# A change to a kernel

A Trainium2 kernel in raw Bass. Each change is traced through the code before it is run; then its result is given, and at the end why.

## The inputs

From the reference program:

~~~python
D_MODEL = 1024
BATCH = 1
SEQ = 2048
DEPTH = 1
DEC_BATCH = 8
DEC_SEQ = 8
PAST_LEN = 2048
PAGE_SIZE = 128
HEAD_DIM = 64
HEADS_PER_GROUP = D_MODEL // 128
ATTN_GROUPS = ((128, 1), (512, 4), (2048, 16))
N_GROUPS = 3
ATTN_HEADS = N_GROUPS * HEADS_PER_GROUP
ATTN_QKV_WIDTH = ATTN_HEADS * HEAD_DIM
ATTN_WIDTH = HEADS_PER_GROUP * HEAD_DIM
ROPE_DIM = HEAD_DIM // 4
ROPE_THETA = 500000.0
BAND_BLOCK = 128
GLA_HEADS = 4
GLA_DK = D_MODEL // 16
GLA_DV = D_MODEL // 8
GLA_KEY_WIDTH = GLA_HEADS * GLA_DK
GLA_VAL_WIDTH = GLA_HEADS * GLA_DV
GLA_GATE_RANK = 16
GLA_TAU = 16.0
GLA_CHUNK = 64
NORM_EPS = 1e-6
IN_WIDTH = 3 * ATTN_QKV_WIDTH + ATTN_WIDTH + 2 * GLA_KEY_WIDTH + 2 * GLA_VAL_WIDTH + GLA_GATE_RANK + 2 * D_MODEL
kernel_name = "dilated_window_gla_hybrid_step"
_drawn_inputs = setup_inputs
def setup_inputs(seed: int = 0) -> dict:
    key = jax.random.key(seed)
    ks = jax.random.split(key, 16)
    f32 = jnp.float32
    w_lens = [min(w, PAST_LEN) for w, _ in ATTN_GROUPS]
    return {
        'x_prompt': jax.random.normal(ks[0], (BATCH, SEQ, D_MODEL), f32),
        'x_sample': jax.random.normal(ks[1], (DEC_BATCH, DEC_SEQ, D_MODEL), f32),
        'cache_kv_w128': jax.random.normal(ks[2], (DEPTH, DEC_BATCH, w_lens[0], 2, HEADS_PER_GROUP, HEAD_DIM), f32),
        'cache_kv_w512': jax.random.normal(ks[3], (DEPTH, DEC_BATCH, w_lens[1], 2, HEADS_PER_GROUP, HEAD_DIM), f32),
        'cache_kv_w2048': jax.random.normal(ks[4], (DEPTH, DEC_BATCH, w_lens[2], 2, HEADS_PER_GROUP, HEAD_DIM), f32),
        'state_gla': jax.random.normal(ks[5], (DEPTH, DEC_BATCH, GLA_HEADS, GLA_DK, GLA_DV), f32),
        'ln_w': 1.0 + 0.01 * jax.random.normal(ks[6], (DEPTH, D_MODEL), f32),
        'w_in': jax.random.normal(ks[7], (DEPTH, D_MODEL, IN_WIDTH), f32) * D_MODEL ** -0.5,
        'w_gla_a2': jax.random.normal(ks[8], (DEPTH, GLA_GATE_RANK, GLA_KEY_WIDTH), f32) * GLA_GATE_RANK ** -0.5,
        'b_gla_a': 0.1 * jax.random.normal(ks[9], (DEPTH, GLA_KEY_WIDTH), f32),
        'gla_norm_w': 1.0 + 0.01 * jax.random.normal(ks[10], (DEPTH, GLA_DV), f32),
        'w_attn_out': jax.random.normal(ks[11], (DEPTH, ATTN_WIDTH, D_MODEL), f32) * ATTN_WIDTH ** -0.5,
        'w_gla_out': jax.random.normal(ks[12], (DEPTH, GLA_VAL_WIDTH, D_MODEL), f32) * GLA_VAL_WIDTH ** -0.5,
        'w_out': jax.random.normal(ks[13], (DEPTH, D_MODEL, D_MODEL), f32) * D_MODEL ** -0.5,
        'final_norm_w': 1.0 + 0.01 * jax.random.normal(ks[14], (D_MODEL,), f32),
    }
def setup_inputs(seed=0):
    import zlib
    import numpy as np
    out = dict(_drawn_inputs(seed))
    spreads = {}
    factors = {'cache_kv_w128': 3.84,
     'cache_kv_w512': 3.854,
     'cache_kv_w2048': 3.788,
     'ln_w': 3.761,
     'gla_norm_w': 8.0,
     'final_norm_w': 5.743}
    for name, (base, spread) in spreads.items():
        noise = np.random.default_rng([zlib.crc32(name.encode()), seed]).standard_normal(out[name].shape)
        drawn = base * np.exp(spread * noise) if base else spread * noise
        out[name] = __import__('jax').numpy.asarray(drawn.astype(out[name].dtype))
    for name, factor in factors.items():
        out[name] = (out[name] * factor).astype(out[name].dtype)
    return out
~~~

## The kernel

This version passes the check below. Parts that the changes do not touch are left out, as marked.

~~~python
from collections import namedtuple
from contextlib import ExitStack
import concourse.bass as bass
from concourse import mybir
F32 = mybir.dt.float32
F32R = mybir.dt.float32r
U32 = mybir.dt.uint32
ALU = mybir.AluOpType
ACT = mybir.ActivationFunctionType
AX_X = mybir.AxisListType.X
ds = bass.ds
D = 1024
SEQ = 2048
DB, T = 8, 8
NS = DB * T
TOK = SEQ + NS
P = 128
KC = D // P
NT = SEQ // P
CH = 512
HD = 64
NH = 8
# ... lines 23 to 25 left out
RANK = 16
# ... lines 27 to 33 left out
WINDOWS = (128, 512, 2048)
# ... lines 35 to 38 left out
TS_W = CH + RANK
# ... lines 40 to 42 left out
    def sb(name, shape, dt=F32):
        return st.enter_context(nc.sbuf_tensor(name, shape, dt))
# ... lines 45 to 55 left out
class Chain:
    def __init__(self, eng, done, at):
        self.eng, self.done, self.at, self.links = eng, done, at, 0
    def __call__(self, instruction):
        instruction.then_inc(self.done, 1)
        self.links += 1
        self.eng.wait_ge(self.done, self.at + self.links)
# ... lines 63 to 71 left out
def cached(A, g, b, kv):
    dil, _ = GROUPS[g]
    cache = A[f"cache_kv_w{WINDOWS[g]}"]
    src = cache[0, ds(b, 1), :, kv, :, :].rearrange("b (l r) h e -> l (b r) (h e)", r=dil)
# ... lines 76 to 80 left out
HTOK = TPH * P
# ... lines 82 to 84 left out
W_RING, RAW_RING, STAGES, ACCS, X_RING, CQ_RING, CK_RING, IDLE = 12, 4, 4, 2, 3, 3, 3, (6, 2)
# ... lines 86 to 105 left out
GH, GK, GV_W = 4, 64, 128
CHUNK = 64
TAU = 16.0
NP = GH // 2
GBLK = CH // P
# ... lines 111 to 113 left out
def plan_attention(begin):
    tasks, first_q = [], []
    def add(g, res, block, prev, queries, half):
        tasks.append(Task(g, res, block, prev, queries, half))
# ... lines 118 to 131 left out
    units, at = [], 0
    for i, x in enumerate(tasks):
        if not x.queries:
            continue
        start = {(0, 1): 33, (0, 0): 60, (1, 2): begin + 29, (1, 1): begin + 53, (1, 0): begin + 77}[x.half, x.g]
        at = max(at, 2 * start)
        for c in range(4):
            units.append(Unit(len(units), i, c, at))
            at += 2 * (c % 2)
    return tasks, units
# ... lines 142 to 151 stand in the diff
    slots, turns = plan_slots()
    NSLOT = len(slots)
    FIRST_ROPE = next(x.s for x in slots if x.chunk < N_ROPED)
    roped_chunk = lambda x: x.chunk < N_ROPED
# ... lines 156 to 174 left out
    for n in range(1, len(heavy)):
        before = heavy[n - 1]
        slack = heavy[n].first - 1 - before.last
        for k in range(KC):
            at = min(before.first + 1 + k, before.last) if k < 4 else before.last + min(k - 4, slack)
# ... lines 180 to 185 left out
    NORM = list(range(TPH)) + [NT] + list(range(TPH, NT))
# ... lines 187 to 189 left out
    items = [(DB, g, 0, t) for g in range(3) for t in range(T)] + \
# ... lines 191 to 197 left out
    tasks, units = plan_attention(begin)
# ... lines 199 to 205 left out
    is_near = lambda x: not tasks[x.i].prev
    q_of = {(x.i, x.c): x.q for x in units}
    last_unit = lambda i: units[u0[i] + 3]
    turn_qk_at, pending = {}, []
    for i, x in enumerate(tasks):
        pending.append((i, 1))
        if not x.queries:
            continue
        pending.append((i, 0))
        last = q_of[i, 0] - 2
        where = [last - 2, last] if len(pending) == 2 else [last - 2, last - 1, last]
        assert not any(at in turn_qk_at for at in where)
        turn_qk_at.update(zip(where, pending))
        pending = []
    for i in u0:
        at = q_of[i, 3] + 5
        assert at not in turn_qk_at
        turn_qk_at[at] = (i, 2)
    tqk_no = {turn_qk_at[at]: n + 1 for n, at in enumerate(sorted(turn_qk_at))}
    turned_first = {what: [sum(1 for i, a in tqk_no if a == kind and tqk_no[i, a] < n) for kind in range(3)]
# ... lines 226 to 232 stand in the diff
    last_of = [max(x.u for x in units if tasks[x.i].half == half) for half in range(2)]
    tasks_by = [len([i for i in u0 if tasks[i].half <= half]) for half in range(2)]
    def stored_by(chunk, half):
        return next(turn.last for turn in turns if turn.half == half and turn.chunk == chunk)
    st, sb, pb, sem = scope(nc)
    with st:
# ... lines 239 to 255 left out
        wr = sb("b_wr", [P, KC, 2 * RANK], F32R)
        wr_raw = sb("b_wr_raw", [P, KC, RANK])
# ... lines 258 to 265 left out
            pT = c_sb("c_pT", [P, 2, 4, P])
# ... lines 267 to 279 left out
        keep = sb("d_keep", [P, CH])
        decay = sb("d_decay", [P, NP, CH // CHUNK])
        gqk = sb("d_gqk", [P, 2, 2, NP, P])
# ... lines 283 to 294 stand in the diff
        p_t = pb("c_p_t", [P, 4, P])
        p_o = pb("c_p_o", [P, 4, P])
        pt_st, _, pt_pb, _ = scope(nc)
        with pt_st:
            pt = pt_pb("a_pt", [P, 2, CH])
# ... lines 300 to 325 left out
        g_const, g_cleared = sem("d_const_in"), sem("d_cleared")
        glr_in, state_moved = sem("d_glr_in"), sem("d_state_moved")
        gqk_in, gv_in = [sem("d_gqk_in0"), sem("d_gqk_in1")], [sem("d_gv_in0"), sem("d_gv_in1")]
        gate_step, scaled_g = sem("d_gate_step"), sem("d_scaled")
        kd_done, kd_evacd, att_done, att_masked = sem("d_kd_done"), sem("d_kd_evacd"), sem("d_att_done"), sem("d_att_masked")
        u_done, inter_done, st_done = sem("d_u_done"), sem("d_inter_done"), sem("d_st_done")
        go_done, go_evacd, squared = sem("d_go_done"), sem("d_go_evacd"), sem("d_squared")
# ... lines 333 to 344 left out
        def recurrence_over(eng, half):
# ... lines 346 to 349 left out
            eng.wait_ge(state_moved, 16 * GH * (2 * half + 1))
# ... lines 351 to 373 left out
        with nc.Block() as block:
            @block.sync
            def _(sp):
# ... lines 377 to 379 left out
                def load_x(i):
                    if i >= X_RING:
                        sp.wait_ge(tr_done, i - X_RING + 1)
                    src = xq if NORM[i] == NT else xp[NORM[i] * P:(NORM[i] + 1) * P, :]
                    sp.dma_start(xs[0:rows_of(i), i % X_RING, :], src).then_inc(x_in[i % X_RING], 16)
# ... lines 385 to 394 left out
                def store(s):
# ... lines 396 to 406 left out
                    src = stage[:, s % STAGES, :]
                    tok = x.half * HTOK + x.t * P
                    if x.kind == "tm":
                        dst = TMs[tok:tok + P, x.chunk * CH:(x.chunk + 1) * CH]
                    elif x.kind == "fm":
                        f, n = divmod(x.t, 2)
                        dst = FMs[f * P:(f + 1) * P, x.half * HTOK + n * CH:x.half * HTOK + (n + 1) * CH]
                    elif x.kind == "glr":
                        dst = GLs[:, x.half * HTOK + x.t * CH:x.half * HTOK + (x.t + 1) * CH]
                        src = stage[0:2 * RANK, s % STAGES, :]
                    elif x.chunk == GQK:
                        dst, src = TSs[:, 0:CH], stage[0:NS, s % STAGES, :]
                    elif x.chunk == GLR:
                        dst, src = TSs[:, CH:TS_W], stage[0:NS, s % STAGES, 0:RANK]
                    else:
                        dst, src = TMs[SEQ:TOK, x.chunk * CH:(x.chunk + 1) * CH], stage[0:NS, s % STAGES, :]
                    sp.dma_start(dst, src).then_inc(stored[s % STAGES], 16)
# ... lines 424 to 433 left out
                def load_qk(i):
                    x = tasks[i]
                    if x.half == 1 and tasks[i - 1].half == 0:
# ... lines 437 to 439 left out
                    for a in range(2):
                        if a or x.queries:
# ... lines 442 to 444 left out
                def load_v(i):
                    x = tasks[i]
# ... lines 447 to 454 left out
                        end = stored_by(chunk, half)
                        for s in range(end - STAGES + 1, end + 1):
                            sp.wait_ge(stored[s % STAGES], stores_of(s) + 16)
# ... lines 458 to 476 stand in the diff
                        sp.wait_ge(scaled_g, n - 1)
                    for a, row in ((0, FM_GQ), (1, FM_GK)):
                        sp.dma_start(gqk[:, n % 2, a, :, :], FMs[row:row + NP * P, :].rearrange(
# ... lines 480 to 483 left out
                    sp.dma_start(gv[:, n % 2, :], TMs[n * P:(n + 1) * P, TM_GV * CH:(TM_GV + 1) * CH]
                                 ).then_inc(gv_in[n % 2], 16)
                def store_state(half):
# ... lines 487 to 497 stand in the diff
                state_at = {t_at[TPH * (half + 1) - 1] // 2 + 3: half for half in range(2)}
# ... lines 499 to 505 stand in the diff
                    v_load_at.setdefault(max(ready, free), []).append(i)
                late_tail, late_main = ending.sync(sp)
                load_x(0)
                sp.dma_start(ident[:, :], A["ident"]).then_inc(ident_in, 16)
                sp.dma_start(lnw[:, :], A["ln_w"]).then_inc(lnw_in, 16)
# ... lines 511 to 519 left out
                for s in range(NSLOT + 1):
# ... lines 521 to 524 left out
                    if s == 3:
                        sp.dma_start(cs[:, :, :, :], A["rope"].rearrange("(t p) (a f) -> p t a f", p=P, a=2)
                                     ).then_inc(const_in, 16)
                    if s == 5:
                        sp.dma_start(mask[:, :], A["masks"][:, 1, :]).then_inc(const_in, 16)
                        sp.dma_start(wr_raw[:, :, :], W[:, :, COL_GLR:COL_GLR + RANK]).then_inc(wr_in, 16)
# ... lines 531 to 555 left out
            def _(pool):
# ... lines 557 to 565 left out
                def copy_window(g, kv, r):
                    win = min(WINDOWS[g], SEQ)
                    cols = slice((3 + 3 * kv + g) * CH, (4 + 3 * kv + g) * CH)
# ... lines 569 to 572 left out
                    if r < 0:
                        new = O[f"kv_w{WINDOWS[g]}_sample"][0, :, :, kv, :, :].rearrange("b t h e -> (b t) (h e)")
                        pool.dma_start(new, TMs[SEQ:TOK, cols]).then_inc(windows_out, 16)
                    else:
                        out = O[f"kv_w{WINDOWS[g]}_prompt"][0, 0, :, kv, :, :].rearrange("s h e -> s (h e)")
                        end = min(r + 256, win)
                        pool.dma_start(out[r:end, :], TMs[SEQ - win + r:SEQ - win + end, cols]).then_inc(windows_out, 16)
                for m, (b, g, c, t) in enumerate(items):
                    u = unit(m)
                    if m == 0 or unit(m - 1) != u:
# ... lines 583 to 585 left out
                        if b < DB:
                            pool.dma_start(ck[:, k, :], cached(A, g, b, 0)[:, c, :]).then_inc(ck_in[k], 16)
# ... lines 588 to 593 left out
                    if b < DB:
                        row = SEQ + T * b + t
                        src, dst = TMs[row:row + 1, g * CH:(g + 1) * CH].to_broadcast([P, CH]), cq[:, m % CQ_RING, :]
                    else:
                        src, dst = new_rows[:, t:t + 1, g * CH:(g + 1) * CH].to_broadcast([DB, T, CH]), cq[0:NS, m % CQ_RING, :]
                    pool.dma_start(dst, src).then_inc(cq_in[m % CQ_RING], 16)
# ... lines 600 to 606 left out
            def _(act):
# ... lines 608 to 642 left out
                def evac(s):
# ... lines 644 to 649 left out
                    out, src = stage[r, s % STAGES, 0:width], acc[r, s % ACCS, 0:width]
                    if x.kind == "tm" and gate_chunk(x):
                        nc.scalar.activation(out, src, ACT.Sigmoid).then_inc(evacd, 1)
                    else:
                        nc.scalar.copy(out, src).then_inc(evacd, 1)
                def gate_new(s):
                    act.wait_ge(added, add_no[s])
                    src = stage[0:NS, s % STAGES, :]
                    if silu_chunk(slots[s]):
                        if slots[s].chunk == TM_GZ:
                            act.wait_ge(silued, max(silu_no[n] for n in silu_no if slots[n].chunk == TM_AZ and n < s))
                        nc.scalar.activation(sgn, src, ACT.Sigmoid).then_inc(gated, 1)
                    else:
                        nc.scalar.activation(src, src, ACT.Sigmoid).then_inc(gated, 1)
                def q_evac(i):
# ... lines 665 to 668 left out
                    nc.scalar.copy(qT[:, n % 2, :, :], p_qk[:, :]).then_inc(q_evacd, 1)
# ... lines 670 to 677 left out
                def o_evac(i):
# ... lines 679 to 682 left out
                    nc.scalar.copy(oT, p_o[:, :, :]).then_inc(o_evacd, 1)
                def o_store(i):
# ... lines 685 to 690 left out
                    nc.scalar.copy(og[:, n % 2, 0:CH], p_qk[:, :]).then_inc(o_turned, 1)
                    act.wait_ge(o_turned, n + 1)
                    act.dma_start(rows_in(tasks[i], OG[:, tasks[i].g, :]), og[:, n % 2, :]).then_inc(og_out[n % 2], 16)
                def pT_evac(x):
# ... lines 695 to 698 left out
                    nc.scalar.copy(pT[:, x.u % 2, b, :], p_t2[x.u % 2][:, b, :]).then_inc(pt_evacd[0], 1)
                def log_sums(k):
                    act.wait_ge(gate_step, G_STEPS * k + 5)
                    nc.scalar.activation(ge[1][:, :, :], ge[1][:, :, :], ACT.Exp).then_inc(gate_step, 1)
                    act.wait_ge(gate_step, G_STEPS * k + 6)
                    nc.scalar.activation(ge[1][:, :, :], ge[1][:, :, :], ACT.Ln, bias=1.0).then_inc(gate_step, 1)
                def decays(k):
                    z, _, b = ge
                    act.wait_ge(gate_step, G_STEPS * k + 11)
                    ends = b[:, :, :].rearrange("p a (c t) -> p a c t", t=CHUNK)[:, :, :, CHUNK - 1]
                    nc.scalar.activation(decay[:, :, :], ends, ACT.Exp, scale=1.0 / TAU).then_inc(gate_step, 1)
                    nc.scalar.activation(z[:, :, :], b[:, :, :], ACT.Exp, scale=1.0 / TAU).then_inc(gate_step, 1)
                def key_decays(k):
                    _, e, b = ge
                    act.wait_ge(gate_step, G_STEPS * k + 11)
                    nc.scalar.activation(e[:, :, :], e[:, :, :], ACT.Exp, scale=-1.0 / TAU).then_inc(gate_step, 1)
                    act.wait_ge(gate_step, G_STEPS * k + 13)
                    nc.scalar.activation(b[:, :, :], b[:, :, :], ACT.Exp, scale=-1.0 / TAU).then_inc(gate_step, 1)
                def kd_evac(n):
                    act.wait_ge(kd_done, n + 1)
                    if n >= 1:
                        act.wait_ge(u_done, 2 * n)
                    nc.scalar.copy(kdT[:, :, :], p_t[:, 0:NP, :]).then_inc(kd_evacd, 1)
                def out_evac(n):
# ... lines 723 to 729 stand in the diff
                        act.wait_ge(squared, n)
                    for h in range(GH):
                        last = nc.scalar.activation(gjunk[:, h, :], gout[:, n % 2, h * GV_W:(h + 1) * GV_W], ACT.Square,
                                                    accum_out=gss[:, GH * n + h:GH * n + h + 1])
# ... lines 734 to 746 left out
                def attend(q):
                    recur(q)
                    late_tail(q - LATE)
                    if q in turn_qk_at and turn_qk_at[q][1] == 0:
                        q_evac(turn_qk_at[q][0])
                    if q in turn_qk_at and turn_qk_at[q][1] == 2:
                        o_store(turn_qk_at[q][0])
                    if q in turn_p_at:
                        pT_evac(turn_p_at[q][0])
                    if q in sum_at and sum_at[q][1].c == 3:
                        o_evac(sum_at[q][1].i)
                    for x in score_at.get(q, ()):
                        exps(x)
# ... lines 760 to 782 left out
                for s in range(NSLOT):
                    if s >= 1:
                        evac(s - 1)
                    if s - 2 in gated_no:
                        gate_new(s - 2)
                    normalise(s)
                    attend(2 * s)
# ... lines 790 to 798 stand in the diff
                late_main()
            @block.vector
            def _(dve):
                V = nc.vector
                def stats(i):
                    r = rows_of(i)
                    x, col = xs[0:r, i % X_RING, :], slice(i, i + 1)
# ... lines 806 to 817 left out
                def subtract_h(i):
# ... lines 819 to 821 left out
                    V.tensor_tensor(lo, pt[:, :, :].rearrange("p a (c t) -> p (a c) t", t=P)[:, :, 0:r], hi.bitcast(F32),
# ... lines 823 to 829 left out
                def rank_weights():
# ... lines 831 to 834 left out
                    V.tensor_copy(wr[:, :, 0:RANK], wr_raw[:, :, :]).then_inc(wr_done, 1)
# ... lines 836 to 875 left out
                def score(m):
# ... lines 877 to 883 left out
                    at = (T * b + t) * NH
# ... lines 885 to 892 left out
                def mask_and_max(x):
# ... lines 894 to 900 left out
                    lo, at = P if is_near(x) else 0, x.u % 2 * 2 * P
                    for h in range(2):
                        hh = 2 * x.c + h
                        last = V.tensor_tensor_reduce(out=sm[:, x.u % 2, h, lo:], in0=p_s[:, h, at + lo:at + 2 * P], in1=mask[:, lo:],
# ... lines 905 to 907 left out
                def pT_evac(x):
                    b = slice(1, 4, 2) if is_near(x) else slice(0, 4)
# ... lines 910 to 913 left out
                def clear(half):
                    attention_over(dve, half)
                    V.memset(keep[:, :], 1.0).then_inc(g_cleared, 1)
                    V.memset(att[:, :, :, :], 0.0).then_inc(g_cleared, 1)
                    V.memset(state[:, :, :, :], 0.0).then_inc(g_cleared, 1)
                    dve.wait_ge(g_cleared, 4 * half + 1)
# ... lines 920 to 926 stand in the diff
                    dve.wait_ge(gate_step, G_STEPS * k + 4)
                    V.scalar_tensor_tensor(out=e[:, :, :], in0=z[:, :, :], scalar=-1.0, in1=z[:, :, :], op0=ALU.mult,
                                           op1=ALU.min).then_inc(gate_step, 1)
                def gate_logs(k):
                    z, e, _ = ge
                    dve.wait_ge(gate_step, G_STEPS * k + 7)
                    V.scalar_tensor_tensor(out=z[:, :, :], in0=z[:, :, :], scalar=0.0, in1=e[:, :, :], op0=ALU.min,
                                           op1=ALU.subtract).then_inc(gate_step, 1)
                def gate_sums(k, a):
                    z, _, b = ge
                    dve.wait_ge(g_cleared, 4 * (k // 2) + 4)
                    dve.wait_ge(gate_step, G_STEPS * k + 8)
                    V.tensor_tensor_scan(b[:, a, :], keep[:, :], z[:, a, :], 0.0, ALU.mult, ALU.add).then_inc(gate_step, 1)
                def gate_rest(k):
                    _, e, b = ge
                    dve.wait_ge(gate_step, G_STEPS * k + 10)
                    chunks = lambda y: y[:, :, :].rearrange("p a (c t) -> p (a c) t", t=CHUNK)
                    V.tensor_tensor(chunks(e), chunks(b), chunks(b)[:, :, CHUNK - 1:CHUNK].to_broadcast(
                        [P, NP * CH // CHUNK, CHUNK]), ALU.subtract).then_inc(gate_step, 1)
                def scale_tile(n):
                    z, e, b = ge
                    t = tile_cols(n)
                    dve.wait_ge(gate_step, G_STEPS * (n // GBLK) + G_STEPS)
                    dve.wait_ge(gqk_in[n % 2], 32 * (n // 2) + 32)
                    V.scalar_tensor_tensor(out=z[:, :, t], in0=gqk[:, n % 2, 0, :, :], scalar=GK ** -0.5, in1=z[:, :, t],
# ... lines 952 to 954 left out
                def keep_causal(n):
# ... lines 956 to 960 left out
                    for h in range(2):
                        last = V.copy_predicated(att[:, h, :, :], cmask[:, :].unsqueeze(1).to_broadcast([P, NP, P]),
                                                 p_s[:, h, 0:NP * P].rearrange("p (a t) -> p a t", a=NP))
                    last.then_inc(att_masked, 1)
                def advance(n, c):
# ... lines 966 to 968 left out
                    elif n >= 1:
                        dve.wait_ge(go_done, n)
                    if n == TPH and c == 0:
# ... lines 972 to 984 stand in the diff
                    if q in gates_of:
                        if gates_of[q] % 2 == 0:
                            clear(gates_of[q] // 2)
# ... lines 988 to 1003 left out
                def attend(q):
                    recur(q)
                    late_tail(q - LATE)
                    if q in turn_qk_at and turn_qk_at[q][1] == 1:
                        k_evac(turn_qk_at[q][0])
                    if q in turn_p_at:
                        pT_evac(turn_p_at[q][1])
                    for x in score_at.get(q, ()):
                        mask_and_max(x)
# ... lines 1013 to 1055 left out
            def _(pe):
# ... lines 1057 to 1090 left out
                def transposes(i, a):
# ... lines 1092 to 1095 left out
                    if a < 2:
                        pe.wait_ge(qk_in[i % 2], 16 * sum(1 + tasks[n].queries for n in range(i % 2, i + 1, 2)))
# ... lines 1098 to 1103 left out
                def scores(x):
# ... lines 1105 to 1109 left out
                    for n in blocks:
                        at = (2 * (x.u % 2) + (n == x.i)) * P
# ... lines 1112 to 1125 left out
                def sums(x):
# ... lines 1127 to 1131 left out
                    for b in ((1,) if near else (0, 1)):
                        for h in range(2):
                            cols = slice((2 * x.c + h) * HD, (2 * x.c + h + 1) * HD)
                            last = nc.tensor.matmul(p_o[HD * h:HD * (h + 1), x.c, :], v[:, (x.i - 1 + b) % 4, cols],
                                                    pT[:, x.u % 2, 2 * h + b, :], start=(b == 1 if near else b == 0),
                                                    stop=(b == 1))
                    last.then_inc(pv_done, 1)
# ... lines 1139 to 1151 stand in the diff
                    pe.wait_ge(scaled_g, n + 1)
                    if n >= 1:
                        pe.wait_ge(kd_evacd, n)
                        pe.wait_ge(att_masked, n)
                    pe.wait_ge(gate_step, G_STEPS * (n // GBLK) + 4)
# ... lines 1157 to 1162 stand in the diff
                            last = nc.tensor.matmul(p_s[:, h, a * P:(a + 1) * P], b[r, a, t], z[r, a, t], start=True, stop=True)
                    last.then_inc(att_done, 1)
                def outer(n):
                    pe.wait_ge(kd_evacd, n + 1)
# ... lines 1167 to 1187 stand in the diff
                    if n >= 1:
                        pe.wait_ge(go_evacd, n)
                    if n % TPH == 0:
                        pe.wait_ge(g_cleared, 4 * (n // TPH) + 4)
# ... lines 1192 to 1200 stand in the diff
                    if q - 1 in tile_of:
                        within(tile_of[q - 1])
                    if q - 3 in tile_of:
                        n = tile_of[q - 3]
# ... lines 1205 to 1210 left out
                def attend(q):
                    recur(q)
                    late_tail(q - LATE)
                    if q in turn_qk_at:
                        transposes(*turn_qk_at[q])
                    for x in turn_p_at.get(q, ()):
                        transpose_p(x)
                    for x in sum_at.get(q, ()):
                        sums(x)
                    for x in score_at.get(q, ()):
                        scores(x)
# ... lines 1222 to 1265 left out
SAMPLE_AT = 8
# ... lines 1267 to 1272 left out
def plan_late(nc):
    held, h_sb, _, _ = scope(nc)
    with held:
        wb = [h_sb("w_wb_hi", [P, 2, D // 2 // P, D], F32R), h_sb("w_wb_lo", [P, 2, D // 2 // P, D], F32R)]
        first, sb, pb, _ = scope(nc)
        with first:
            G = dict(
                wa=sb("g_wa", [RANK, GH * GK]), ba=sb("g_ba", [P, 8]), raw=sb("g_raw", [NS, TS_W]),
# ... lines 1281 to 1286 left out
            E = dict(vc=[sb("e_vc_whi", [P, 4, CH])])
            G["state"] = sb("g_state", [P, DB, NP, 2 * GV_W])
# ... lines 1289 to 1301 left out
        then, sb, pb, _ = scope(nc)
# ... lines 1303 to 1311 left out
def finish(nc, A, S, O, ident, sT, wl, sn, gss, buffers, sb, sem, over, spare):
# ... lines 1313 to 1349 left out
    bank, p_o, g_bank = E["bank"], E["p_o"], E["g_bank"]
    p_s = bank[0][:, 0:3 * P].rearrange("p (g t) -> p g t", g=3)
# ... lines 1352 to 1396 left out
    def gla_over(eng):
        eng.wait_ge(g_u_read, DB * NP)
        eng.wait_ge(g_squared, 1)
        eng.wait_ge(g_stored, 16 + 16 * GH)
# ... lines 1401 to 1407 left out
    def wb_piece(i):
        a, c = divmod(i, G4)
        src = A["w_gla_out" if a else "w_attn_out"].rearrange("a (c p) e -> p (a c) e", p=P)[:, c, :]
# ... lines 1411 to 1413 left out
    def sync(sp):
        def load_v(w):
# ... lines 1416 to 1418 left out
            if r == 0:
                src = A[f"cache_kv_w{WINDOWS[0]}"][0, 2 * n:2 * n + 2, :, 1, :, :].rearrange("b l h e -> l b (h e)")
                dst = vc(w)[:, 0:2, :]
            elif r < 3:
                src, dst = cached(A, 1, 2 * n + r - 1, 1), vc(w)
            else:
                c, b = divmod(r - 3, 2)
                src, dst = cached(A, 2, 2 * n + b, 1)[:, 4 * c:4 * c + 4, :], vc(w)
            sp.dma_start(dst, src).then_inc(vc_in[w % VSLOTS], 16)
# ... lines 1428 to 1454 left out
        def load_x(t):
            if t >= 2:
                sp.wait_ge(stored[t % 2], 16 * (t // 2))
            src = A["x_sample"].rearrange("b t d -> (b t) d") if t == SAMPLE_AT else A["x_prompt"][0, tokens(t), :]
            sp.dma_start(x[0:rows_of(t), t % 2, :], src).then_inc(x_in[t % 2], 16)
        def tail(q):
# ... lines 1461 to 1466 left out
            if q == 0:
                over.recurrence_over(sp, 1)
                sp.dma_start(mask[:, :, :], A["dec_mask"]).then_inc(mask_in, 16)
# ... lines 1470 to 1476 left out
        def main():
            sp.wait_ge(over.mm_done, over.products)
            for dst, src in ((g_raw[:, :], TSs), (g_wa[:, :], A["w_gla_a2"].rearrange("a r k -> (a r) k")),
                             (g_ba[:, 0:NP], A["b_gla_a"]), (g_cmask[:, :], A["sample_mask"]),
                             (g_bmask[:, :], A["batch_mask"])):
                sp.dma_start(dst, src).then_inc(g_in, 16)
            wb_after = (6, 7, 9, 10, 14, 15, 18, 20)
            for w in range(VSLOTS, V_PER_PAIR * NPAIR):
                load_v(w)
                if w == 5:
# ... lines 1487 to 1490 left out
                    sp.dma_start(diag[:, :], A["dec_diag"]).then_inc(gw_in, 16)
                    sp.dma_start(gw[:, :], A["gla_norm_w"].rearrange("a (p b) -> p (a b)", b=1)).then_inc(gw_in, 16)
# ... lines 1493 to 1514 left out
            sp.dma_start(fw[:, :], A["final_norm_w"].rearrange("(a d) -> a d", a=1).to_broadcast([P, D])).then_inc(fw_in, 16)
# ... lines 1516 to 1552 left out
    def tensor(pe):
# ... lines 1554 to 1593 left out
        def gla_turn():
# ... lines 1595 to 1597 left out
            nc.tensor.transpose(p_r, g_raw[:, 4 * P:4 * P + RANK], ident[0:NS, 0:NS]).then_inc(g_step, 1)
# ... lines 1599 to 1614 left out
        def gla_out():
            pe.wait_ge(g_st_in, 16 + 16 * GH)
# ... lines 1617 to 1622 left out
            for h in range(GH):
                cols = slice(GV_W * h, GV_W * (h + 1))
# ... lines 1625 to 1627 left out
        def gla_outer(j):
# ... lines 1629 to 1631 left out
            for a in range(NP):
                cols = slice(2 * GV_W * a, 2 * GV_W * (a + 1))
# ... lines 1634 to 1762 left out
    def scalar(act):
# ... lines 1764 to 1787 left out
        def split_wb_hi(i):
# ... lines 1789 to 1793 left out
            else:
                nc.scalar.copy(hi, w_raw[:, i % 2, :]).then_inc(w_hi, 1)
        def gla_copies():
            act.wait_ge(g_step, 1)
            nc.scalar.copy(g_fr[:, :], p_r).then_inc(g_step, 1)
            nc.scalar.copy(g_f[:, :, :], p_f).then_inc(g_step, 1)
# ... lines 1800 to 1811 left out
        def gla_output():
            act.wait_ge(g_o_done, 1)
            nc.scalar.copy(g_out[:, :], p_go).then_inc(g_o_evacd, 1)
# ... lines 1815 to 1828 left out
        def split_wo_hi(c):
# ... lines 1830 to 1833 left out
            nc.scalar.copy(wo_hi[:, c, :], wo_raw[c % 4]).then_inc(w_hi, 1)
# ... lines 1835 to 1852 left out
        def low_branches(t):
            act.wait_ge(m_in[t % 2], 16 * (t // 2) + 16)
            act.wait_ge(g1_done, t + 1)
            nc.scalar.copy(m[NS:P, t % 2, :, :], p_b[NS:P, :, :]).then_inc(lows, 1)
        def low_outputs(t):
            act.wait_ge(x_in[t % 2], 16 * (t // 2) + 16)
            act.wait_ge(g2_done, t + 1)
            nc.scalar.copy(x[NS:P, t % 2, :], p_z[NS:P, :]).then_inc(lows, 1)
# ... lines 1861 to 1878 left out
        def store(t):
            act.wait_ge(y_step, Y_STEPS * t + 9)
            dst = O["y_sample"].rearrange("b t d -> (b t) d") if t == SAMPLE_AT else O["y_prompt"][0, tokens(t), :]
            act.dma_start(dst, x[0:rows_of(t), t % 2, :]).then_inc(stored[t % 2], 16)
# ... lines 1883 to 1942 left out
    def vector(dve):
        V = nc.vector
# ... lines 1945 to 1977 left out
        def clear():
# ... lines 1979 to 1984 left out
            V.memset(gss[NS:P, NT * GH:], 1.0).then_inc(cleared, 1)
# ... lines 1986 to 1999 left out
        def output(n):
            dve.wait_ge(v_used, V_PER_PAIR * (n + 1))
            dve.wait_ge(gw_in, 32)
            V.tensor_tensor(po[:, :], p_o[:, n % 2, :], diag[:, :], ALU.mult).then_inc(outed, 1)
# ... lines 2004 to 2080 left out
        def gn_sums():
            dve.wait_ge(g_squared, 1)
            dve.wait_ge(cleared, 4)
            V.tensor_scalar(gn[:, 0, :], gss[:, :], 1.0 / GV_W, EPS, ALU.mult, ALU.add).then_inc(gn_step, 1)
# ... lines 2085 to 2252 left out
def decoder_step(nc, A, O):
    S = {name: nc.dram_tensor(name, shape, F32, kind="Internal").ap()
         for name, shape in (("tm", (TOK, TM_W)), ("ts", (NS, TS_W)), ("fm", (CH, SEQ)), ("gl", (2 * RANK, SEQ)),
                             ("og", (SEQ, 3, OG_W)), ("ol", (TOK, GH * GV_W)), ("oa", (NS * NH, HD)), ("st", (GH, GK, GV_W)))}
    st, sb, _, sem = scope(nc)
    with st:
# ... lines 2259 to 2265 left out
        project(nc, A, S, O, ident, sT, sn, gss,
                lambda tail_sb, over, spare: finish(nc, A, S, O, ident, sT, wl, sn, gss, buffers, tail_sb, sem, over, spare))
# ... lines 2268 to 2274 left out
def _constants():
# ... lines 2276 to 2285 left out
    chunk_mask = ((k >= q) & (k // CHUNK == q // CHUNK)).astype(np.uint32)
# ... lines 2287 to 2298 left out
def kernel(**inputs):
# ... lines 2300 to 2303 left out
    arrays, A = {}, {}
# ... lines 2305 to 2307 left out
    for name, a in [(n, inputs[n]) for n in _INS] + sorted(_constants().items()):
        a = np.ascontiguousarray(a)
        arrays["in_" + name] = a
        A[name] = nc.dram_tensor("in_" + name, a.shape, mybir.dt.from_np(a.dtype), kind="ExternalInput").ap()
    O = {name: nc.dram_tensor("out_" + name, shape, F32, kind="ExternalOutput").ap() for name, shape in _OUTS}
# ... lines 2313 to 2315 left out
~~~

## The check

Each version is built for the chip and then run in the instruction-level simulator with its race detector on. The run must end, and the outputs must be finite and agree with the reference within bounds. A version can fail by a data race, a semaphore race, a deadlock, NaN or inf, wrong values, a read of memory that it has not written, or a refusal by the build. The simulator fills memory that was never written with NaN and refuses most reads of bytes that still belong to an earlier tile.

## Change 1, to the kernel above

~~~diff
--- before.py
+++ after.py
@@ -142,10 +142,10 @@
 def plan_recurrence(starts):
     gate_at, tile_at = {}, {}
     for k in range(NT // GBLK):
-        at = 2 * starts[k // 2] if k % 2 == 0 else tile_at[GBLK * k - 1] + 8
+        at = 2 * starts[k // 2] - 1 if k % 2 == 0 else tile_at[GBLK * k - 1] + 8
         gate_at[k] = at
         for j in range(GBLK):
-            tile_at[GBLK * k + j] = at + 10 + 6 * j
+            tile_at[GBLK * k + j] = at + (11 if k % 2 == 0 else 10) + 6 * j
     return gate_at, tile_at
 def project(nc, A, S, O, ident, sT, sn, gss, late_stage):
     TMs, TSs, FMs, GLs, OG, OL, ST = S["tm"], S["ts"], S["fm"], S["gl"], S["og"], S["ol"], S["st"]
@@ -226,7 +226,7 @@
                     for what, n in tqk_no.items()}
     k_no = {i: n[1] + 1 for (i, a), n in turned_first.items() if a == 1}
     q_no = {i: n[0] + 1 for (i, a), n in turned_first.items() if a == 0}
-    tqk_slot = {what: at // 2 for at, what in turn_qk_at.items()}
+    tqk_free = {what: (at + 1) // 2 for at, what in turn_qk_at.items()}
     g_at, t_at = plan_recurrence((80, begin + 97))
     gates_of, tile_of = {q: k for k, q in g_at.items()}, {q: n for n, q in t_at.items()}
     LATE = t_at[NT - 1] + 7
@@ -283,12 +283,12 @@
         gv = sb("d_gv", [P, 2, GH * GV_W])
         kdT = sb("d_kdT", [P, NP, P])
         att = sb("d_att", [P, 2, NP, P])
-        state = sb("d_state", [P, 2, NP, 2 * GV_W])
+        state = sb("d_state", [P, 2, NP, GV_W])
         gout = sb("d_gout", [P, 2, GH * GV_W])
         gjunk = sb("d_gjunk", [P, GH, GV_W])
-        wa = sb("d_wa", [2 * RANK, GH * GK])
+        wa = sb("d_wa", [2 * RANK * NP, P])
         ba = sb("d_ba", [P, NP])
-        glr = sb("d_glr", [2 * RANK, CH])
+        glr = sb("d_glr", [2 * RANK * NP, CH])
         cmask = sb("d_cmask", [P, P], U32)
         acc = pb("b_acc", [P, ACCS, CH])
         p_s = pb("c_p_s", [P, 2, CH])
@@ -458,19 +458,21 @@
                 def load_recurrence(half):
                     attention_over(sp, half)
                     w_a2 = A["w_gla_a2"].rearrange("a r k -> (a r) k")
-                    for dst, src in ((wa[0:RANK, :], w_a2), (wa[RANK:, :], w_a2), (ba[:, :], A["b_gla_a"]),
-                                     (cmask[:, :], A["chunk_mask"])):
+                    for n in range(2 * NP):
+                        sp.dma_start(wa[n * RANK:(n + 1) * RANK, :], w_a2[:, n // 2 * P:(n // 2 + 1) * P]).then_inc(g_const, 16)
+                    for dst, src in ((ba[:, :], A["b_gla_a"]), (cmask[:, :], A["chunk_mask"])):
                         sp.dma_start(dst, src).then_inc(g_const, 16)
                 def load_state():
                     sp.wait_ge(g_cleared, 8)
                     for h in range(GH):
-                        r, cols = slice(GK * (h % 2), GK * (h % 2) + GK), slice(GV_W * (h % 2), GV_W * (h % 2) + GV_W)
-                        sp.dma_start(state[r, 0, h // 2, cols], ST[h]).then_inc(state_moved, 16)
+                        r = slice(GK * (h % 2), GK * (h % 2) + GK)
+                        sp.dma_start(state[r, 0, h // 2, :], ST[h]).then_inc(state_moved, 16)
                 def load_rank(k):
                     chunk_stored(GLR, k // 2)
                     if k % 2:
                         sp.wait_ge(gate_step, G_STEPS * (k - 1) + 2)
-                    sp.dma_start(glr[:, :], GLs[:, k * CH:(k + 1) * CH]).then_inc(glr_in, 16)
+                    for a in range(NP):
+                        sp.dma_start(glr[2 * RANK * a:2 * RANK * (a + 1), :], GLs[:, k * CH:(k + 1) * CH]).then_inc(glr_in, 16)
                 def load_tile(n):
                     chunk_stored(GQK, n // TPH)
                     if n % TPH >= 2:
@@ -487,11 +489,11 @@
                     tiles = TPH * (half + 1)
                     sp.wait_ge(st_done, 2 * tiles)
                     for h in range(GH):
-                        r, cols = slice(GK * (h % 2), GK * (h % 2) + GK), slice(GV_W * (h % 2), GV_W * (h % 2) + GV_W)
+                        r = slice(GK * (h % 2), GK * (h % 2) + GK)
                         dst = O["gla_prompt"][0, 0, h] if half else ST[h]
-                        sp.dma_start(dst, state[r, 0, h // 2, cols]).then_inc(state_moved, 16)
-                first_at = {q // 2 - 2: k // 2 for k, q in g_at.items() if k % 2 == 0}
-                rank_at = {(q - 4 if k % 2 == 0 else q - 10) // 2: k for k, q in g_at.items()}
+                        sp.dma_start(dst, state[r, 0, h // 2, :]).then_inc(state_moved, 16)
+                first_at = {(q + 1) // 2 - 2: k // 2 for k, q in g_at.items() if k % 2 == 0}
+                rank_at = {(q - 3 if k % 2 == 0 else q - 10) // 2: k for k, q in g_at.items()}
                 tile_load_at = {}
                 for n, q in t_at.items():
                     tile_load_at.setdefault((g_at[n // GBLK] - 2 if n % TPH < 2 else t_at[n - 2] + 6) // 2 + 1, []).append(n)
@@ -499,7 +501,7 @@
                 qk_load_at, v_load_at = {}, {}
                 for i, x in enumerate(tasks):
                     ready = max(stored_by(3 * a + x.g, x.half) + 3 for a in range(3))
-                    free = tqk_slot[i - 2, 0 if tasks[i - 2].queries else 1] + 1 if i >= 2 else 0
+                    free = tqk_free[i - 2, 0 if tasks[i - 2].queries else 1] if i >= 2 else 0
                     qk_load_at.setdefault(max(ready, free), []).append(i)
                     user = max((n for n in u0 if n <= i - 3), default=None)
                     free = (last_unit(user).q + 4) // 2 + 1 if user is not None else 0
@@ -723,7 +725,8 @@
                     act.wait_ge(go_done, n + 1)
                     if n >= 2:
                         act.wait_ge(ol_out[n % 2], 16 * (n // 2))
-                    nc.scalar.copy(gout[:, n % 2, :], p_o[:, :, :]).then_inc(go_evacd, 1)
+                    nc.scalar.copy(gout[:, n % 2, :].rearrange("p (a h e) -> p a h e", a=NP, h=2),
+                                   p_s[:, :, NP * P:].rearrange("p h (a e) -> p a h e", a=NP)).then_inc(go_evacd, 1)
                     act.wait_ge(go_evacd, n + 1)
                     act.dma_start(OL[n * P:(n + 1) * P, :], gout[:, n % 2, :]).then_inc(ol_out[n % 2], 16)
                     if n >= 1:
@@ -790,9 +793,9 @@
                     early, late = [j for j in prep_at.get(s, ()) if j % KC < 4], [j for j in prep_at.get(s, ()) if j % KC >= 4]
                     for j in early:
                         split_hi(j)
+                    attend(2 * s + 1)
                     for j in late:
                         split_hi(j)
-                    attend(2 * s + 1)
                 evac(NSLOT - 1)
                 for q in range(2 * NSLOT, max(2 * NSLOT, LATE + 11)):
                     attend(q)
@@ -920,7 +923,7 @@
                     V.memset(keep[:, :].rearrange("p (c t) -> p c t", t=CHUNK)[:, :, 0:1], 0.0).then_inc(g_cleared, 1)
                 def gate_signs(k):
                     z, e, _ = ge
-                    dve.wait_ge(g_const, 64 * (k // 2 + 1))
+                    dve.wait_ge(g_const, 96 * (k // 2 + 1))
                     dve.wait_ge(gate_step, G_STEPS * k + 2)
                     for a in range(NP):
                         V.tensor_scalar(z[:, a, :], p_s[:, a, :], ba[:, a:a + 1], None, ALU.add).then_inc(gate_step, 1)
@@ -972,13 +975,10 @@
                         dve.wait_ge(state_moved, 32 * GH)
                     if n + c >= 1:
                         dve.wait_ge(st_done, 2 * n + c)
-                    for h in range(GH):
-                        a, r = h // 2, slice(GK * (h % 2), GK * (h % 2) + GK)
-                        cols = slice(GV_W * (h % 2), GV_W * (h % 2) + GV_W)
-                        m = 2 * (n % GBLK) + c
-                        last = V.scalar_tensor_tensor(out=state[r, 1 - c, a, cols], in0=state[r, c, a, cols],
-                                                      scalar=decay[r, a, m:m + 1],
-                                                      in1=pt[r, c, 2 * GV_W * a + cols.start:2 * GV_W * a + cols.stop],
+                    m = 2 * (n % GBLK) + c
+                    for a in range(NP):
+                        last = V.scalar_tensor_tensor(out=state[:, 1 - c, a, :], in0=state[:, c, a, :],
+                                                      scalar=decay[:, a, m:m + 1], in1=pt[:, c, GV_W * a:GV_W * (a + 1)],
                                                       op0=ALU.mult, op1=ALU.add)
                     last.then_inc(st_done, 1)
                 def recur(q):
@@ -1139,13 +1139,14 @@
                 def gates(k):
                     if k % 2 == 0:
                         attention_over(pe, k // 2)
-                    pe.wait_ge(g_const, 64 * (k // 2 + 1))
-                    pe.wait_ge(glr_in, 16 * (k + 1))
+                    pe.wait_ge(g_const, 96 * (k // 2 + 1))
+                    pe.wait_ge(glr_in, 16 * NP * (k + 1))
                     if k % 2:
                         pe.wait_ge(att_masked, GBLK * k)
+                        pe.wait_ge(go_evacd, GBLK * k)
                     for a in range(NP):
-                        nc.tensor.matmul(p_s[:, a, :], wa[:, a * P:(a + 1) * P], glr[:, :], start=True, stop=True
-                                         ).then_inc(gate_step, 1)
+                        r = slice(2 * RANK * a, 2 * RANK * (a + 1))
+                        nc.tensor.matmul(p_s[:, a, :], wa[r, :], glr[r, :], start=True, stop=True).then_inc(gate_step, 1)
                 def within(n):
                     z, e, b = ge
                     t = tile_cols(n)
@@ -1157,6 +1158,8 @@
                     for a in range(NP):
                         last = nc.tensor.transpose(p_t[:, a, :], e[:, a, t], ident[:, :])
                     last.then_inc(kd_done, 1)
+                    if n >= 1:
+                        pe.wait_ge(go_evacd, n)
                     for a in range(NP):
                         for h in range(2):
                             r = slice(GK * h, GK * h + GK)
@@ -1167,21 +1170,22 @@
                     pe.wait_ge(gv_in[n % 2], 16 * (n // 2) + 16)
                     if n >= 1:
                         pe.wait_ge(st_done, 2 * n)
-                    for a in range(NP):
-                        cols = slice(2 * GV_W * a, 2 * GV_W * (a + 1))
+                    for h in range(GH):
+                        r = slice(GK * (h % 2), GK * (h % 2) + GK)
                         for c in range(2):
                             t = slice(CHUNK * c, CHUNK * c + CHUNK)
-                            last = nc.tensor.matmul(pt[:, c, cols], kdT[t, a, :], gv[t, n % 2, cols], start=True, stop=True)
-                            if a == NP - 1:
+                            last = nc.tensor.matmul(pt[r, c, GV_W * (h // 2):GV_W * (h // 2 + 1)], kdT[t, h // 2, r],
+                                                    gv[t, n % 2, GV_W * h:GV_W * (h + 1)], start=True, stop=True)
+                            if h == GH - 1:
                                 last.then_inc(u_done, 1)
                 def inter(n, c):
                     z, t = ge[0], n % GBLK * P + CHUNK * c
                     if n + c >= 1:
                         pe.wait_ge(st_done, 2 * n + c)
-                    for a in range(NP):
-                        cols = slice(2 * GV_W * a, 2 * GV_W * (a + 1))
-                        last = nc.tensor.matmul(outs[CHUNK * c:CHUNK * (c + 1), cols], z[:, a, t:t + CHUNK], state[:, c, a, :],
-                                                start=False, stop=(a == NP - 1))
+                    for h in range(GH):
+                        a, r = h // 2, slice(GK * (h % 2), GK * (h % 2) + GK)
+                        last = nc.tensor.matmul(outs[CHUNK * c:CHUNK * (c + 1), h % 2, GV_W * a:GV_W * (a + 1)],
+                                                z[r, a, t:t + CHUNK], state[r, c, a, :], start=False, stop=(a == NP - 1))
                     return last
                 def intra(n):
                     pe.wait_ge(att_masked, n + 1)
@@ -1192,9 +1196,10 @@
                         if n:
                             pe.wait_ge(state_moved, 32 * GH)
                     for h in range(GH):
-                        cols = slice(GV_W * h, GV_W * (h + 1))
-                        nc.tensor.matmul(outs[:, cols], att[:, h % 2, h // 2, :], gv[:, n % 2, cols], start=(h == 0), stop=False)
-                outs = p_o[:, :, :].rearrange("p c t -> p (c t)")
+                        a = h // 2
+                        nc.tensor.matmul(outs[:, h % 2, GV_W * a:GV_W * (a + 1)], att[:, h % 2, a, :],
+                                         gv[:, n % 2, GV_W * h:GV_W * (h + 1)], start=(a == 0), stop=False)
+                outs = p_s[:, :, NP * P:]
                 def recur(q):
                     if q in gates_of:
                         gates(gates_of[q])
~~~

### Trace

1. Hunks in order.
 - `plan_recurrence`: even gates one q earlier.
 - `tqk_slot` becomes `tqk_free`.
 - `state` loses half its width; `wa` and `glr` go to 64 rows.
 - `load_recurrence`, `load_state`, `load_rank`, `store_state`: new slices, six constant DMAs, two `glr` DMAs.
 - `first_at`, `rank_at`, `qk_load_at`: slot formulas.
 - `out_evac`: reads `p_s` columns 256 up instead of `p_o`.
 - ACT loop: late `split_hi` after `attend(2 * s + 1)`.
 - `gate_signs`, `gates`: 96 per half, `glr_in` 32 per block, row-sliced matmuls, a new `go_evacd` wait.
 - `advance`: two full-partition instructions.
 - `within`: new `go_evacd` wait.
 - `outer`, `inter`, `intra`, `outs`: per-head matmuls into `pt` and `p_s`.

2. Schedule numbers. Old k=0: gate 160, tile 0 at 170. New: gate 159, tile 0 at 159+11=170, tile 3 at 188. k=1: 188+8=196, tile 4 at 206. Tiles are unmoved; only even gates move. `first_at`: (159+1)//2-2=78, formerly 78. `rank_at`: (159-3)//2=78, formerly 78. `load_tile(0)` and `load_tile(1)` move from slot 80 to (157)//2+1=79, still after the slot of `load_recurrence` and its `attention_over`. Could SP wait there for a store it issues later? The wait is the one in `chunk_stored`, but the turn table is left out, so the exact margin is not printed. The deciding numbers are unseen; nothing printed makes it fail.

3. Does gate 159 wait on attention work issued later? Half 0, group 0 starts at q=120. `at += 2 * (c % 2)` gives 4 q per task; if the half has eight such tasks (1024 tokens in blocks of 128), the last unit is near 150 and its output turn at 155. Gate 159 lies after that. The second half starts group 0 at `begin + 77` and its gates at `begin + 97`, the same 20-slot distance as 60 to 80. Closed, as far as the printed plan goes.

4. `tqk_free`: at odd, (at+1)//2 equals at//2+1, unchanged. At even, the load moves to slot at/2, the slot in which PE makes the transpose at q=2s. SP could then block on PE within the same slot. That transpose uses a load issued for task i-2, far earlier on SP, and the PE and ACT work before it uses ring entries freed by older stores. The wait lines 437 to 439 are left out; no cycle appears in the print.

5. Gate constants. `for n in range(2 * NP)` writes rows 0-15 and 16-31 from columns 0-127, and rows 32-47 and 48-63 from columns 128-255. So `wa[r, :]` for a=0 and a=1 is the right weight block against both rank copies. Four plus two DMAs give 6*16=96, matching both waits. `glr` rows 0-31 and 32-63 each receive all 32 rows of `GLs`. Two DMAs per k give 32(k+1), which `16 * NP * (k + 1)` asks in full. Block 1's DMAs are issued only after `gate_step >= 2`, so block 0's full count was already consumed; partial fills cannot mix.

6. Are the two gate matmuls legal? K=32 operands start at partitions 0 and 32, which are row tiles. The Trainium skill's PSUM page says two row tiles may not write one bank at once. The outputs are `p_s[:, 0, :]` and `p_s[:, 1, :]`, 2 KiB each, so separate banks. Closed.

7. `outer`. For h=3, c=1: `kdT[64:128, 1, 64:128]` by `gv[64:128, n%2, 384:512]` goes to `pt[64:128, 1, 128:256]`. K is 64 tokens and M 64 keys. Row tile c always writes bank c; h%2 selects a column tile at partition 0 or 64. Each group is one `start=True` matmul, so clearing bits harms no sum. `u_done` rises at h=3 for c=0 and c=1, still two per tile, and matmuls finish in program order, so the first rise covers all heads of c=0.

8. `advance` reads `pt[:, c, GV_W * a:GV_W * (a + 1)]`: partitions 0-63 are head 2a, 64-127 head 2a+1, matching step 7 and the `state` rows. One PSUM tensor input, one SBUF tensor, all starting at partition 0. Both a writes are covered by the final `st_done`; the count 2n+c is kept. DMA slices `state[r, 0, h // 2, :]` are [64, 128], the shape of `ST[h]`.

9. `intra`/`inter` accumulation. `intra` order: h=0 starts bank 0, h=1 starts bank 1, h=2 and h=3 are `start=False` at columns 128-255 of the outs view. The Trainium skill's PSUM page says a first matmul clears the written bits of the whole bank in its quadrants, so h=2 and h=3 overwrite cleanly. `inter` then adds: rows 64*(h%2), bank h%2, output partitions 64c. Row tile and bank again agree. Operands `z[r, ...]` and `state[r, ...]` share partitions.

10. Can `within(n+1)`, whose `start=True` matmuls hit the same two banks, clear those bits before `inter(n, 1)`? `within` now has `pe.wait_ge(go_evacd, n)` before its score matmuls, and `go_evacd` follows `go_done`, after all inter products. So the bits are no longer needed and the bank is read out. In tile n itself, scores precede intra, and their DVE reads end first through `pe.wait_ge(att_masked, n + 1)`.

11. PSUM collisions on `p_s`. ACT's `out_evac(n)` reads after `go_done`; PE's next write waits `go_evacd`; DVE's `keep_causal(n+1)` follows that write. Block 1's gates wait `att_masked` 4 and `go_evacd` 4. `within` waits `gate_step` at +4, after both DVE reads of the gate sums. Half 1's attention scores reuse `p_s` after tile 7: does anything hold them until `out_evac(7)`? The body of `recurrence_over` and lines 1105 to 1109 are left out; the previous use of `p_o` by both phases needed the same protection on the p_o side, but whether scores take it is not printed.

12. Can the new waits deadlock? `within(n)` runs at t(n)+1 = t(n-1)+7. The transposes and `kd_done` come before the wait, so ACT's `kd_evac(n)` is not blocked by it. `out_evac(n-1)` needs `go_done`, made by PE earlier in its order. The q at which ACT runs it is in left-out lines; `LATE = t_at[NT - 1] + 7` fits a tile ending by about then. No cycle is shown.

13. `out_evac` layout: source `p h (a e) -> p a h e` meets destination `(a h e)`, so head 2a+h lands at 128*(2a+h). Both have four dims, in fp32, PSUM to SBUF on ACT: legal. `gss` and `OL` order is unchanged.

14. ACT reorder: late `split_hi` follows `attend(2 * s + 1)`. A cycle needs DVE to await a late split before work that ACT's attend needs. DVE's slot loop is left out; unresolved, with no printed evidence of failure.

15. Space: `state` falls from 4096 to 2048 bytes per partition and `wa` from 1024 to 512; `glr` stays at 2048. No growth.

16. Weighing. No fault is certain. The riskiest access is the outs region sharing banks with `p_s` scores, closed by `pe.wait_ge(go_evacd, n)` in `within`. The remaining risks are a hang from the tighter waits or a collision at the half boundary, both in unseen lines. The forecast is a pass.

Verdict before the run: it passes the check (chance of passing: 75 in 100).

### Result

The version passed the check. It also gave the right result on a Trainium2 chip.

## Why change 1 passed

A near version failed with a data race:

~~~text
RaceCondition: Single-core race (core 0)
WRITE(d_glr) without proper synchronization with prior op READ(c_pT) which is PE instruction #2664, but this WRITE is only synchronized with PE instructions through #2660. The current op is SDMA packets on HWDGE queue of SP (qSPDynamicHW) engines 0,1,2,3,4,5,6,7,8,9,10,11,12,13,14,15 (#179 on engine 0).
Prior Instruction I-15966 :  PE Matmult out=[dt.float32@c_p_o_set+33024:[[512, 64], [1, 128]]] in=[dt.float32@c_pT_set+384:[[1024, 128], [1, 128]], dt.float32@c_v_set+1856:[[2048, 128], [1, 64]]] start_tensor_calc=False stop_tensor_calc=True tile_size=(128, 64) tile_position=(0, 64)  update:S[c_pv_done]++1
[cut]
~~~

From that version to this one:

~~~diff
--- before.py
+++ after.py
@@ -494,5 +494,5 @@
                         sp.dma_start(dst, state[r, 0, h // 2, :]).then_inc(state_moved, 16)
                 first_at = {(q + 1) // 2 - 2: k // 2 for k, q in g_at.items() if k % 2 == 0}
-                rank_at = {(q - 4 if k % 2 == 0 else q - 10) // 2: k for k, q in g_at.items()}
+                rank_at = {(q - 3 if k % 2 == 0 else q - 10) // 2: k for k, q in g_at.items()}
                 tile_load_at = {}
                 for n, q in t_at.items():
@@ -1159,4 +1159,6 @@
                         last = nc.tensor.transpose(p_t[:, a, :], e[:, a, t], ident[:, :])
                     last.then_inc(kd_done, 1)
+                    if n >= 1:
+                        pe.wait_ge(go_evacd, n)
                     for a in range(NP):
                         for h in range(2):
~~~

Moving the even gates one q earlier, for `k=0` from q=160 to q=159, could most easily have broken the SP load order. `load_recurrence` holds SP at `attention_over(sp, half)` until the attention buffers may be overwritten; its body is left out. `load_rank` has no such wait in its printed lines for even `k`, so its slot must not come before `load_recurrence`.

The formula `(q + 1) // 2 - 2` gives slot 78 for q=159. The near version kept `q - 4`, so (159-4)//2 = 77: `load_rank(0)` ran one slot ahead of the guard. For the second half, `begin + 94` came before `begin + 95` in the same way. This version has `q - 3`, giving 78 and `begin + 95`. The order of the two calls inside one slot is in left-out lines. The other difference, the `go_evacd` wait in `within`, holds PE before its score matmuls; it puts no wait before SP's `glr` DMA, so it is not what removes the reported race.

The message names the pair: a DMA WRITE of `d_glr` on the SP queue against PE's READ of `c_pT`, by a matmul that updates `c_pv_done`, the `sums` product. SP was synchronized with PE only through #2660, while the read is #2664. The two names evidently share bytes. The rule is from the code and message: a recurrence buffer that shares bytes with an attention buffer may not be written before `attention_over`. Which half raced is not printed.

The trace in hindsight. The forecast was right. The real risk was touched, not identified: step 2 computed slot 78 for both `first_at` and `rank_at`, but did not say that the equality is what keeps `load_rank` behind `attention_over`, or that the old `q - 4` would give 77. Step 16 named another access as riskiest; the near version also lacked the wait that closes it, and no run shown tests that wait alone.

Step 12 is false in "t(n)+1 = t(n-1)+7" as a general claim: at tile 4 it is 207, against 188 for tile 3, a distance of 19.

Steps 2, 4, 11, 12 and 14 rested partly on left-out lines. The pass settles, for these runs, the doubts of steps 4, 12 and 14 about a hang and of step 11 about the half boundary; the chip also gave the right result.

To carry over. When a phase's start moves by one q and slots are found by floor division, recompute for the new parity the slot of each load into reused memory, and check that none falls before the load that carries the phase's guard wait.
